# A change to a kernel

A Trainium2 kernel in raw Bass for eight cores. Each change is traced through the code before it is run; then its result is given, and at the end why.

## The inputs

From the reference program:

~~~python
D_MODEL = 2048
BATCH = 1
SEQ = 256
DEPTH = 1
GRID_W = 64
NA_HEADS = 16
NA_HEAD_DIM = 64
NA_WIDTH = NA_HEADS * NA_HEAD_DIM
NA_WIN_R = 8
NA_WIN_C = 16
GLA_HEADS = 4
GLA_DK = D_MODEL // (2 * GLA_HEADS)
GLA_DV = D_MODEL // GLA_HEADS
GLA_K = GLA_HEADS * GLA_DK
GLA_V = GLA_HEADS * GLA_DV
GLA_GATE_RANK = 16
GLA_TAU = 16.0
GLA_CHUNK = 64
PEER_HEADS = 8
PEER_NKEYS = 128
PEER_N = PEER_NKEYS * PEER_NKEYS
PEER_DKEY = 256
PEER_TOPK = 16
PEER_BLOCK = 128
PLE_DIM = 256
LN_EPS = 1e-5
DEEPNORM_ALPHA = (2.0 * DEPTH) ** 0.25
DEEPNORM_BETA = (8.0 * DEPTH) ** -0.25
IN_SPLITS = (NA_WIDTH, NA_WIDTH, NA_WIDTH, GLA_K, GLA_K, GLA_V, GLA_V, GLA_GATE_RANK, GLA_GATE_RANK, D_MODEL, D_MODEL)
IN_WIDTH = sum(IN_SPLITS)
IN_SPLIT_POINTS = tuple(int(c) for c in np.cumsum(IN_SPLITS)[:-1])
kernel_name = 'hybrid_natten_gla_peer_encoder'
_drawn_inputs = setup_inputs
def setup_inputs(seed: int = 0) -> dict:
    key = jax.random.key(seed)
    ks = jax.random.split(key, 25)
    def nrm(k, shape, scale):
        return jax.random.normal(k, shape, jnp.float32) * scale
    L, D = DEPTH, D_MODEL
    return {
        'x': nrm(ks[0], (BATCH, SEQ, D), 1.0),
        'p': nrm(ks[1], (L, BATCH, SEQ, PLE_DIM), 1.0),
        'ln_emb_g': 1.0 + nrm(ks[2], (D,), 0.02),
        'ln_emb_b': nrm(ks[3], (D,), 0.02),
        'w_in': nrm(ks[4], (L, D, IN_WIDTH), D ** -0.5),
        'b_in': nrm(ks[5], (L, IN_WIDTH), 0.01),
        'na_rpb': nrm(ks[6], (L, NA_HEADS, 2 * NA_WIN_R - 1, 2 * NA_WIN_C - 1), 0.1),
        'gla_gk_up_f': nrm(ks[7], (L, GLA_GATE_RANK, GLA_K), GLA_GATE_RANK ** -0.5),
        'gla_gk_bias_f': nrm(ks[8], (L, GLA_K), 0.01),
        'gla_gk_up_b': nrm(ks[9], (L, GLA_GATE_RANK, GLA_K), GLA_GATE_RANK ** -0.5),
        'gla_gk_bias_b': nrm(ks[10], (L, GLA_K), 0.01),
        'gla_norm_g': 1.0 + nrm(ks[11], (L, GLA_DV), 0.02),
        'w_proj_a': nrm(ks[12], (L, NA_WIDTH, D), NA_WIDTH ** -0.5),
        'w_proj_b': nrm(ks[13], (L, GLA_V, D), GLA_V ** -0.5),
        'w_out': nrm(ks[14], (L, D, D), DEEPNORM_BETA * D ** -0.5),
        'ln_a_g': 1.0 + nrm(ks[15], (L, D), 0.02),
        'ln_a_b': nrm(ks[16], (L, D), 0.02),
        'peer_wq': nrm(ks[17], (L, D, PEER_HEADS * PEER_DKEY), D ** -0.5),
        'peer_sub_keys': nrm(ks[18], (L, PEER_HEADS, 2, PEER_NKEYS, PEER_DKEY // 2), (PEER_DKEY // 2) ** -0.5),
        'peer_u': nrm(ks[19], (L, PEER_N, D), D ** -0.5),
        'peer_v': nrm(ks[20], (L, PEER_N, D), DEEPNORM_BETA),
        'w_ple': nrm(ks[21], (L, PLE_DIM, D), DEEPNORM_BETA * PLE_DIM ** -0.5),
        'w_ple_gate': nrm(ks[22], (L, D, D), D ** -0.5),
        'ln_b_g': 1.0 + nrm(ks[23], (L, D), 0.02),
        'ln_b_b': nrm(ks[24], (L, D), 0.02),
    }
def setup_inputs(seed=0):
    import zlib
    import numpy as np
    out = dict(_drawn_inputs(seed))
    spreads = {}
    factors = {'b_in': 2.969,
     'na_rpb': 2.956,
     'gla_gk_bias_f': 8.0,
     'gla_gk_bias_b': 8.0,
     'gla_norm_g': 3.68,
     'ln_b_g': 2.88,
     'ln_b_b': 2.837}
    for name, (base, spread) in spreads.items():
        noise = np.random.default_rng([zlib.crc32(name.encode()), seed]).standard_normal(out[name].shape)
        drawn = base * np.exp(spread * noise) if base else spread * noise
        out[name] = jnp.asarray(drawn.astype(out[name].dtype))
    for name, factor in factors.items():
        out[name] = (out[name] * factor).astype(out[name].dtype)
    return out
~~~

## The kernel

This version passes the check below. Parts that the changes do not touch are left out, as marked.

~~~python
from contextlib import ExitStack
import concourse.bass as bass
from concourse import mybir
CORES = 8
P = 128
D = 2048
T = 256
OWN = T // CORES
KC = D // P
FOLD = P // OWN
FW = D // FOLD
BLOCKS = T // P
NA_HEADS, NA_DIM, GRID_W, WIN_R, WIN_C = 16, 64, 64, 8, 16
NA_W = NA_HEADS * NA_DIM
GLA_HEADS, DK, DV, RANK, TAU = 4, 256, 512, 16, 16.0
GLA_K = GLA_HEADS * DK
KB = GLA_K // P
PEER_HEADS, NKEYS, TOPK = 8, 128, 16
HP = 2 * PEER_HEADS
SLOTS = PEER_HEADS * TOPK * OWN // P
PLE = 256
EPS = 1e-5
ALPHA = 2.0 ** 0.25
LOWEST = -3.0e38
MASKED = -1.0e30
DECAY_W = T + OWN
NEAR_COLS = OWN + WIN_C // 2
NEAR = T // GRID_W * NEAR_COLS
FAR = NEAR - P
FAR_V = NA_W // FOLD
C_NQ, C_NK, C_NV = 0, NA_W, 2 * NA_W
C_GQ, C_GK = 3 * NA_W, 3 * NA_W + GLA_K
C_GV = C_GK + GLA_K
C_GG = C_GV + D
C_LR = C_GG + D
C_GA = C_LR + 2 * RANK
C_GB = C_GA + D
RING = 9
TILE = D
HEAVY = {"gk": T, "nk": NEAR, "nv": NEAR}
SHARE = {"gk": 9, "nk": 5, "nv": 5}
SPREAD = ("gq", "nq", "gg", "ga", "gb", "gv", "pb")
LATE = ("pa", "wo", "wq", "pg", "ple")
TILES_OF = {"gq": 8, "nq": 8, "gk": 8, "nk": 8, "nv": 8, "gg": KC, "ga": KC, "gb": KC, "gv": KC, "pa": NA_W // P,
            "pb": KC, "wo": KC, "wq": KC, "pg": KC, "ple": PLE // P}
LEAD, TRAIL = 10, 10
IN_COLS = {"gq": C_GQ, "nq": C_NQ, "gk": C_GK, "nk": C_NK, "nv": C_NV, "gg": C_GG, "ga": C_GA, "gb": C_GB, "gv": C_GV}
IN_AT = {m: sum(TILES_OF[n] for n in list(IN_COLS)[:i]) for i, m in enumerate(IN_COLS)}
def _stream():
    lights = [(m, k) for m in SPREAD for k in range(TILES_OF[m])]
    heavies = [(m, k) for m in HEAVY for k in range(TILES_OF[m])]
    order, done, share = [], 0, 0
    for m, k in heavies:
        upto = LEAD + share * (len(lights) - TRAIL - LEAD) // sum(SHARE[n] for n, _ in heavies)
        order += lights[done:upto] + [(m, k)]
        done, share = upto, share + SHARE[m]
    order += lights[done:] + [(m, k) for m in LATE for k in range(TILES_OF[m])]
    for at, tile in ((2, ("rank", 0)), (4, ("up", 0)), (8, ("up", 1))):
        order.insert(at, tile)
    return order
STREAM = _stream()
AT = {tile: n for n, tile in enumerate(STREAM)}
DONE = {m: AT[m, n - 1] + 1 for m, n in TILES_OF.items()}
GATHERS = len(STREAM)
ROWS_RING = 6
TURN = 9
U_RING = 2 + ROWS_RING
V_RING = U_RING + (RING - ROWS_RING) + 2
LIGHT = SPREAD + LATE + ("y",)
LIGHT_AT = {m: n for n, m in enumerate(LIGHT)}
LIGHT_BANK = {m: 4 + n % 2 for n, m in enumerate(LIGHT)}
SHORT = (["gq_t", "nq_t", "att", "att_t", "h_own", "row_sums"] +
         [f"att_h{n}" for n in range(KC // 4)] +
         ["norm", "na_s0", "na_s1", "na_p0", "na_p1", "o_t", "na_out", "na_out_t", "m_t", "a_sum", "a_var", "h2_t"] +
         [f"rows{n}" for n in range(FOLD)] +
         ["pq_t", "key_scores", "b_sum", "b_var"])
SHORT_AT = {name: n for n, name in enumerate(SHORT)}
FOLDED = ["a_g", "a_b", "b_g", "b_b", "norm", "gg", "ga", "gb", "gv", "q"]
V_GAIN, V_SHIFT = 0, KC
V_GK = 2 * KC
V_NK = V_GK + KB
V_NV = V_NK + KB
V_RANK = V_NV + KB
V_COLS = V_RANK + 1
K_IOTA = 0
K_PART = K_IOTA + P
K_VEC = K_PART + 1
K_MASK = K_VEC + V_COLS
K_COLS = K_MASK + 2 * BLOCKS * OWN
class Line:
    def __init__(self, eng, sem, nop=False):
        self.eng, self.sem, self.n, self.nop = eng, sem, 0, nop
    def step(self, ins):
        self.n += 1
        ins.then_inc(self.sem, 1)
        self.eng.wait_ge(self.sem, self.n)
        if self.nop:
            self.eng.nop(nofuse=True)
def encoder_layer(nc, x_in, consts, folded, na_bias, w_in, w_rank, decay_up,
                  w_proj_a, w_proj_b, w_out, p_t, w_ple, peer_wq, keys, w_ple_gate, peer_u, peer_v, out):
    F32, U32, BF16 = mybir.dt.float32, mybir.dt.uint32, mybir.dt.bfloat16
    ALU, ACT, AX = mybir.AluOpType, mybir.ActivationFunctionType, mybir.AxisListType
    with ExitStack() as ctx:
        def sb(name, cols, dt=F32):
            return ctx.enter_context(nc.sbuf_tensor(name, [P, cols], dt))
        def sem(name):
            return ctx.enter_context(nc.semaphore(name))
        ring = sb("weight_ring", RING * TILE)
        const = sb("constants", K_COLS)
        made = sb("tables", 3 * P)
        fold = sb("folded_tables", 3 * FW)
        xn = sb("x_normed", BLOCKS * D)
        h_t = sb("h_features", KC * T)
        logs = sb("decay_logs", 2 * BLOCKS * GLA_K)
        decay = sb("decays", 2 * KB * DECAY_W)
        k_t = sb("keys_by_feature", KB * T)
        bias = sb("na_bias_table", 4 * NEAR)
        gq = sb("gla_q", DK)
        nq = sb("na_q", 256)
        gq_t = sb("gla_q_t", DK)
        nq_t = sb("na_q_t", 256)
        att = sb("gla_att", BLOCKS * P)
        att_b = sb("gla_att_back", BLOCKS * P)
        rank_t = sb("rank_t", T)
        y_t = sb("na_out_t", KB * OWN)
        row_sums = sb("att_row_sums", P)
        group_sums = sb("att_group_sums", P)
        h_own = sb("h_own", FW)
        silu = sb("gla_gate", FW)
        sig_a = sb("sig_a", FW)
        sig_b = sb("sig_b", FW)
        tmp = sb("folded_tmp", FW)
        cur = sb("folded_sum", FW)
        h2 = sb("h2_own", FW)
        rest = sb("residual2", FW)
        t_a = sb("transposed_a", FW)
        t_b = sb("transposed_b", FW)
        p_own = sb("p_t_own", PLE // P * OWN)
        ones = sb("ones", P)
        eps = sb("eps", 1)
        w_sel = sb("expert_weight_sel", SLOTS * OWN)
        ln_st = sb("norm_stats", BLOCKS * 4 * 6)
        ln_mv = sb("norm_mean_var", 2 * BLOCKS)
        ln_sd = sb("norm_std", 2 * BLOCKS)
        ln_shift = sb("norm_shift", 1)
        small = sb("small", 32)
        hidden = sb("hidden", 3 * SLOTS)
        gate = sb("expert_gate", SLOTS)
        experts = sb("expert_index", SLOTS, U32)
        experts_v = sb("expert_index_once", SLOTS, U32)
        pick = sb("picks_by_token", 8 * OWN)
        pick_u = sb("pick_ranks", 3 * OWN, U32)
        rank_u = sb("expert_ranks", 3 * P, U32)
        small_b = sb("rank_tables", 7 * P, BF16)
        top_i = sb("top_index", 4 * TOPK, U32)
        pair_p = sb("pair_pos", 2 * TOPK, U32)
        ranks = sb("pair_ranks", 4 * TOPK, U32)
        logs_abs = decay[:, 0:2 * BLOCKS * GLA_K]
        att_h = decay[:, 0:KC * P]
        na_v = logs[:, 0:NA_W + FAR_V]
        na_s = logs[:, 2 * NA_W:2 * NA_W + 4 * NEAR]
        na_pt = logs[:, 3 * NA_W:3 * NA_W + 5 * P]
        key_t = xn[:, 0:HP * NKEYS]
        rows = xn[:, D:2 * D]
        scores = h_t[:, 0:4 * NKEYS]
        score_rest = h_t[:, 512:1024]
        pairs = h_t[:, 1024:1536]
        pair_rest = h_t[:, 1536:2048]
        match = h_t[:, 2048:2560]
        top_v = h_t[:, 2560:2624]
        top_f = h_t[:, 2624:2688]
        pair_v = h_t[:, 2688:2720]
        ranks_f = h_t[:, 2720:2784]
        row_col = h_t[:, 2784:2848]
        gate_sum = h_t[:, 2848:2852]
        row_of = decay[:, 0:D].bitcast(BF16)
        col_of = logs[:, 0:D].bitcast(BF16)
        row_t = k_t[:, 0:D].bitcast(BF16)
        place_of = decay[:, 0:OWN * P]
        tile_of = logs[:, D:2 * D]
        tile_w = logs[:, 0:OWN * SLOTS]
        looked = h_t[:, 0:OWN // 2 * P]
        held, held_t, total, above, ident_b, rank_hi, rank_lo = (small_b[:, n * P:(n + 1) * P] for n in range(7))
        row_p, col_p, id_p, rank_p, tile_p, line_p, w_p, spare_p = (pick[:, n * OWN:(n + 1) * OWN] for n in range(8))
        ps = ctx.enter_context(nc.psum_tensor("psum", [P, 8 * FW], F32))
        def bank(n, a=0, b=FW, p0=0, p1=P):
            return ps[p0:p1, n * FW + a:n * FW + b]
        vec = const[:, K_VEC:K_VEC + V_COLS]
        ident, same, group = (made[:, n * P:(n + 1) * P] for n in range(3))
        token = same[:, 0:OWN]
        iota = const[:, K_IOTA:K_IOTA + TOPK]
        iota_all = const[:, K_IOTA:K_IOTA + P]
        iota_tile = const[:, K_IOTA:K_IOTA + SLOTS]
        def mask(d):
            a = K_MASK + d * BLOCKS * OWN
            m = const[:, a:a + BLOCKS * OWN].rearrange("p (j i) -> p j i", j=BLOCKS)
            return m.unsqueeze(2).to_broadcast([P, BLOCKS, GLA_HEADS, OWN])
        def near_of(k):
            return logs[:, k * P:(k + 1) * P]
        def far_of(k):
            a = 2688 + k * FAR if k < 12 else 3712 + (k - 12) * FAR
            return logs[:, a:a + FAR]
        def decay_by_block(d):
            return decay[:, d * KB * DECAY_W:(d + 1) * KB * DECAY_W].rearrange("p (f c) -> p f c", c=DECAY_W)
        def scanned_by_block(d):
            return logs[:, d * KB * T:(d + 1) * KB * T].rearrange("p (f t) -> p f t", t=T)
        def folded_table(name, a=0, b=FW):
            n = FOLDED.index(name)
            return 32 * (n % 4), n // 4 * FW + a, n // 4 * FW + b
        def column(at):
            return vec[:, at:at + 1]
        def slot(pos, a=0, b=TILE, p0=0, p1=P):
            s = pos % RING * TILE
            return ring[p0:p1, s + a:s + b]
        def rows_place(n):
            return n % U_RING if n < SLOTS else (U_RING + n - SLOTS) % V_RING
        def rows_slot(n, a=0, b=TILE):
            homes = ([xn[:, 0:D], h_t[:, D:2 * D]] + [slot(GATHERS + i) for i in range(ROWS_RING)] +
                     [slot(GATHERS + i) for i in range(ROWS_RING, RING)] + [k_t[:, 0:D], h_t[:, 0:D]])
            return homes[rows_place(n)][:, a:b]
        def rows_count(n):
            return sum(rows_place(i) == rows_place(n) for i in range(n + 1))
        landed = [sem(f"tile_landed_{n}") for n in range(RING)]
        gathered = [sem(f"rows_gathered_{n}") for n in range(V_RING)]
        x_landed = [sem(f"x_landed_{n}") for n in range(BLOCKS)]
        consts_landed, fold_landed, tables_made, own_landed, keys_landed = (sem(n) for n in (
            "consts_landed", "folded_landed", "tables_made", "own_landed", "keys_landed"))
        tile_used, hidden_done, rows_used = sem("tile_used"), sem("hidden_done"), sem("rows_used")
        consts_set = sem("consts_set")
        dve_line, act_line, top_line = sem("dve_line"), sem("act_line"), sem("top_line")
        emb_var, emb_std, emb_shift = sem("emb_var"), sem("emb_std"), sem("emb_shift")
        normed = [sem("normed_0"), sem("normed_1")]
        turned, feat_act, feat_dve = sem("x_turned"), sem("features_act"), sem("features_dve")
        rank_taken, z_min, z_abs = (sem(n) for n in ("rank_taken", "z_min", "z_abs"))
        log_done, logs_ready, decayed = sem("log_done"), sem("logs_ready"), sem("decayed")
        logs_scanned, exponents_ready, decay_taken = sem("logs_scanned"), sem("exponents_ready"), sem("decay_taken")
        same_run_set, near_ready = sem("same_run_set"), sem("near_ready")
        short_done = sem("short_done")
        short_taken = [sem("short_taken_6"), sem("short_taken_7")]
        light_taken = [sem("light_taken_4"), sem("light_taken_5")]
        heavy_act, heavy_dve = sem("all_tokens_taken_act"), sem("all_tokens_taken_dve")
        att_ready, sums_ready, shift_ready = sem("att_ready"), sem("row_sums_ready"), sem("att_shift_ready")
        gg_sig, a_sig, b_sig, rms_done = (sem(n) for n in ("gla_gate_sig", "sig_a_ready", "sig_b_ready", "rms_done"))
        na_max, na_exp, na_probs = sem("na_max"), sem("na_exp"), sem("na_probs")
        gains_done = sem("gains_done")
        merged, ln_square, h2_ready, out_ready = (sem(n) for n in (
            "merged", "ln_square", "h2_ready", "out_ready"))
        ple_sig, rest_ready, gates_shifted, gates_exp = (sem(n) for n in (
            "ple_sig", "residual2_ready", "gates_shifted", "gates_exp"))
        experts_ready, gelu_done, weights_ready = sem("experts_ready"), sem("gelu_done"), sem("expert_weights_ready")
        picks_coded, counted, held_ready, held_turned = (sem(n) for n in (
            "picks_coded", "experts_counted", "experts_held", "held_turned"))
        held_taken, picks_turned, picks_taken, ranked = (sem(n) for n in (
            "held_taken", "picks_turned", "picks_taken", "experts_ranked"))
        ranks_split, looked_up, lookup_taken, placed = (sem(n) for n in (
            "ranks_split", "ranks_looked_up", "lookup_taken", "picks_placed"))
        listed, once_ready, weights_placed, weights_moved = (sem(n) for n in (
            "experts_listed", "experts_once_ready", "weights_placed", "weights_moved"))
        out_stored = sem("out_stored")
        def short_bank(name):
            return 6 + SHORT_AT[name] % 2
        def wait_short(eng, name):
            eng.wait_ge(short_done, SHORT_AT[name] + 1)
        def wait_short_taken(eng, name):
            n = SHORT_AT[name]
            eng.wait_ge(short_taken[n % 2], n // 2 + 1)
        def wait_light_taken(eng, m):
            n = LIGHT_AT[m]
            eng.wait_ge(light_taken[n % 2], n // 2 + 1)
        emitted = []
        def short_free(pe, name):
            n = SHORT_AT[name]
            emitted.append(name)
            assert len(emitted) == n + 1
            if n >= 2:
                pe.wait_ge(short_taken[n % 2], n // 2)
        block = ctx.enter_context(nc.Block())
        @block.sync
        def _(sp):
            def source(m, k):
                whole = {"pa": w_proj_a, "pb": w_proj_b, "wo": w_out, "wq": peer_wq, "pg": w_ple_gate, "ple": w_ple}
                if m in whole:
                    return slot(AT[m, k]), whole[m][k * P:(k + 1) * P, :]
                if m in IN_AT:
                    return slot(AT[m, k]), w_in[IN_AT[m] + k]
                if m == "rank":
                    return slot(AT[m, k], 0, KC * 2 * RANK), w_rank
                return slot(AT[m, k], 0, GLA_K, 32 * k, 32 * k + RANK + 1), decay_up[k]
            for tt in range(BLOCKS):
                sp.dma_start(xn[:, tt * D:(tt + 1) * D], x_in[tt]).then_inc(x_landed[tt], 16)
            sp.dma_start(const[:], consts).then_inc(consts_landed, 16)
            for r in range(4):
                sp.dma_start(fold[32 * r:32 * r + FOLD, :], folded[r]).then_inc(fold_landed, 16)
            for pos, (m, k) in enumerate(STREAM):
                if pos >= RING:
                    sp.wait_ge(tile_used, pos - RING + 1)
                dst, src = source(m, k)
                sp.dma_start(dst, src).then_inc(landed[pos % RING], 16)
            sp.wait_ge(out_ready, 1)
            sp.dma_start(out, tmp[:]).then_inc(out_stored, 16)
            sp.wait_ge(out_stored, 16)
        @block.gpsimd
        def _(pool):
            pool.wait_ge(tile_used, AT["gk", 0])
            pool.dma_start(bias[:], na_bias).then_inc(own_landed, 16)
            pool.dma_start(p_own[:], p_t).then_inc(own_landed, 16)
            pool.wait_ge(decay_taken, 5)
            pool.wait_ge(feat_act, 4)
            pool.wait_ge(feat_dve, 4)
            for k in range(KC):
                h = h_t[:, k * T:(k + 1) * T].rearrange("p (r c) -> p r c", c=GRID_W)
                pool.tensor_copy(near_of(k).rearrange("p (r c) -> p r c", c=OWN), h[:, :, 0:OWN]).then_inc(near_ready, 1)
                pool.tensor_copy(far_of(k).rearrange("p (r c) -> p r c", c=NEAR_COLS - OWN), h[:, :, OWN:NEAR_COLS]).then_inc(near_ready, 1)
            wait_short(pool, f"att_h{KC // 4 - 1}")
            pool.dma_start(key_t, keys).then_inc(keys_landed, 16)
            pool.wait_ge(experts_ready, 1)
            for n in range(2 * SLOTS):
                g = n % SLOTS
                if n < SLOTS:
                    if n == 1:
                        pool.wait_ge(picks_coded, 1)
                    elif 2 <= n < U_RING:
                        pool.wait_ge(tile_used, GATHERS + n - 2 - RING + 1)
                    elif n >= U_RING:
                        pool.wait_ge(hidden_done, n - U_RING + 1)
                    pool.indirect_dma_start(
                        out=rows_slot(n), out_offset=None, in_=peer_u,
                        in_offset=bass.IndirectOffsetOnAxis(ap=experts[:, g:g + 1], axis=0),
                    ).then_inc(gathered[rows_place(n)], 16)
                    continue
                if g == 0:
                    pool.wait_ge(once_ready, 1)
                if g < RING - ROWS_RING:
                    pool.wait_ge(tile_used, GATHERS + ROWS_RING + g - RING + 1)
                elif g == RING - ROWS_RING:
                    pool.wait_ge(looked_up, OWN // 4)
                elif g == RING - ROWS_RING + 1:
                    pool.wait_ge(lookup_taken, OWN // 4)
                elif g < V_RING:
                    pool.wait_ge(hidden_done, SLOTS - V_RING + g + 1)
                else:
                    pool.wait_ge(rows_used, g - V_RING + 1)
                pool.indirect_dma_start(
                    out=rows_slot(n), out_offset=None, in_=peer_v,
                    in_offset=bass.IndirectOffsetOnAxis(ap=experts_v[:, g:g + 1], axis=0),
                    bounds_check=NKEYS * NKEYS - 1, oob_is_err=False,
                ).then_inc(gathered[rows_place(n)], 16)
        @block.tensor
        def _(pe):
            def mm(dst, lhs, rhs, start, stop):
                return pe.matmul(dst, lhs, rhs, start=start, stop=stop, skip_group_check=True)
            def spread(dst, name, a=0, b=FW, stop=True):
                p, a, b = folded_table(name, a, b)
                return mm(dst, group[p:p + FOLD, :], fold[p:p + FOLD, a:b], True, stop)
            def arrive(pos):
                pe.wait_ge(landed[pos % RING], 16 * (pos // RING + 1))
            pe.wait_ge(tables_made, 1)
            for tt in range(BLOCKS):
                pe.wait_ge(normed[tt], 1)
                for c in range(KC):
                    a = tt * D + c * P
                    ins = pe.transpose(bank(c // 2, c % 2 * T + tt * P, c % 2 * T + (tt + 1) * P), xn[:, a:a + P], ident)
                    if tt == BLOCKS - 1 and c % 4 == 3:
                        ins.then_inc(turned, 1)
            pe.wait_ge(feat_act, 4)
            pe.wait_ge(feat_dve, 4)
            pe.wait_ge(fold_landed, 16 * 4)
            pe.wait_ge(consts_set, 1)
            def low_rank():
                arrive(AT["rank", 0])
                for k in range(KC):
                    for d in range(2):
                        a = (2 * k + d) * RANK
                        ins = mm(bank(0, 0, T, 32 * d, 32 * d + RANK), slot(AT["rank", 0], a, a + RANK),
                                 h_t[:, k * T:(k + 1) * T], k == 0, k == KC - 1)
                ins.then_inc(tile_used, 1)
            def expand(d):
                if d == 0:
                    pe.wait_ge(rank_taken, 1)
                else:
                    pe.wait_ge(z_abs, 1)
                arrive(AT["up", d])
                r = slice(32 * d, 32 * d + RANK + 1)
                for fb in range(KB):
                    o = fb % 2 * T
                    ins = mm(bank(fb // 2, o, o + T), slot(AT["up", d], fb * P, (fb + 1) * P, r.start, r.stop), rank_t[r, :],
                             True, True)
                ins.then_inc(tile_used, 1)
            def own_columns(c):
                return lambda k: h_t[:, k * T:k * T + OWN]
            def blocks_of(t):
                return lambda c: lambda k: t[:, k % 4 * P + k // 4 * OWN:k % 4 * P + (k // 4 + 1) * OWN]
            def light(m, k, lhs, table):
                pos, b = AT[m, k], LIGHT_BANK[m]
                wide = m not in ("gq", "nq")
                width = FW if wide else FW // 2
                per = 1 if wide else 2
                if k == 0:
                    if LIGHT_AT[m] >= 2:
                        wait_light_taken(pe, LIGHT[LIGHT_AT[m] - 2])
                    if m == "gv":
                        p, a, z = folded_table("gv")
                        mm(bank(b), group_sums[p:p + FOLD, :], fold[p:p + FOLD, a:z], True, False)
                    elif table is not None:
                        spread(bank(b, 0, width), *table, stop=False)
                arrive(pos)
                last = k == TILES_OF[m] - 1
                for j in range(per):
                    for c in range(FOLD):
                        a = j * (D // 2) + c * width
                        ins = mm(bank(b, 0, width, OWN * c, OWN * (c + 1)), lhs(c)(per * k + j), slot(pos, a, a + width),
                                 table is None and k == 0, last and j == per - 1)
                ins.then_inc(tile_used, 1)
            def by_row(kk):
                return h_t[:, kk * T:(kk + 1) * T].rearrange("p (r c) -> p r c", c=GRID_W)
            def by_near(t):
                return t.rearrange("p (r c) -> p r c", c=NEAR_COLS)
            def heavy(m, k):
                pos, tokens = AT[m, k], HEAVY[m]
                if k == 0:
                    n = list(HEAVY).index(m)
                    if n > 0:
                        pe.wait_ge(heavy_act, n)
                        pe.wait_ge(heavy_dve, n)
                    else:
                        pe.wait_ge(z_abs, 2)
                arrive(pos)
                if m == "nv" and k == 0:
                    pe.wait_ge(near_ready, 2 * KC)
                for j in range(2):
                    kk, last = 2 * k + j, k == 7 and j == 1
                    if m == "nv":
                        for n in range(2):
                            a = j * (D // 2) + n * FW
                            mm(bank(n), near_of(kk), slot(pos, a, a + FW), kk == 0, last)
                        for q in range(FOLD):
                            a = j * (D // 2) + q * FAR_V
                            ins = mm(bank(2, 0, FAR_V, FAR * q, FAR * (q + 1)), far_of(kk),
                                     slot(pos, a, a + FAR_V), kk == 0, last)
                        continue
                    for fb in range(KB):
                        a, o = j * (D // 2) + fb * P, fb % 2 * T
                        if m == "nk":
                            dst, src = by_near(bank(fb // 2, o, o + tokens)), by_row(kk)[:, :, 0:NEAR_COLS]
                        else:
                            dst, src = bank(fb // 2, o, o + tokens), h_t[:, kk * T:kk * T + tokens]
                        ins = mm(dst, slot(pos, a, a + P), src, kk == 0 and fb % 2 == 0, last)
                ins.then_inc(tile_used, 1)
            def turn(name, src, blocks, dst=None):
                b = short_bank(name)
                short_free(pe, name)
                for n in range(blocks):
                    ins = pe.transpose(bank(b, n * P, (n + 1) * P), src[:, n * P:(n + 1) * P], ident)
                ins.then_inc(short_done, 1)
            def gla_att():
                pe.wait_ge(decayed, 1)
                pe.wait_ge(consts_landed, 16)
                b = short_bank("att")
                short_free(pe, "att")
                for d in range(2):
                    for kb in range(2):
                        for h in range(GLA_HEADS):
                            a = (d * KB + 2 * h + kb) * DECAY_W
                            ins = mm(bank(b, d * T, (d + 1) * T, OWN * h, OWN * (h + 1)), decay[:, a + T:a + T + OWN],
                                     decay[:, a:a + T], kb == 0, kb == 1)
                ins.then_inc(short_done, 1)
            def att_turned():
                wait_short_taken(pe, "att")
                short_free(pe, "att_t")
                for d in range(2):
                    for jb in range(BLOCKS):
                        o = (jb * 2 + d) * P
                        ins = pe.transpose(bank(short_bank("att_t"), o, o + P), tmp[:, d * T + jb * P:d * T + (jb + 1) * P],
                                           ident)
                ins.then_inc(short_done, 1)
            def att_row_sums():
                pe.wait_ge(att_ready, 1)
                short_free(pe, "row_sums")
                for jb in range(BLOCKS):
                    ins = mm(bank(short_bank("row_sums"), 0, P), ones[:], att[:, jb * P:(jb + 1) * P], jb == 0, jb == BLOCKS - 1)
                ins.then_inc(short_done, 1)
            def att_of_h(n):
                name = f"att_h{n}"
                short_free(pe, name)
                for q in range(4):
                    for jb in range(BLOCKS):
                        a = jb * D + (4 * n + q) * P
                        ins = mm(bank(short_bank(name), q * P, (q + 1) * P), xn[:, a:a + P], att[:, jb * P:(jb + 1) * P],
                                 jb == 0, jb == BLOCKS - 1)
                ins.then_inc(short_done, 1)
            def own_rows():
                short_free(pe, "h_own")
                for j in range(KC // FOLD):
                    for c in range(FOLD):
                        k = j + c * (KC // FOLD)
                        ins = mm(bank(short_bank("h_own"), j * P, (j + 1) * P, OWN * c, OWN * (c + 1)),
                                 h_t[:, k * T:k * T + OWN], ident, True, True)
                ins.then_inc(short_done, 1)
            def short_table(job, name):
                short_free(pe, job)
                spread(bank(short_bank(job)), name).then_inc(short_done, 1)
            def na_scores(e):
                name = f"na_s{e}"
                pe.wait_ge(heavy_act, 2)
                pe.wait_ge(heavy_dve, 2)
                wait_short_taken(pe, "nq_t")
                short_free(pe, name)
                r = slice(64 * e, 64 * e + 64)
                for b in range(2):
                    for c in range(FOLD):
                        ins = mm(bank(short_bank(name), b * NEAR, (b + 1) * NEAR, OWN * c, OWN * (c + 1)),
                                 nq_t[r, b * P + c * OWN:b * P + (c + 1) * OWN],
                                 k_t[r, (2 * c + b) * T:(2 * c + b) * T + NEAR], True, True)
                ins.then_inc(short_done, 1)
            def na_turn(jb):
                name = f"na_p{jb}"
                pe.wait_ge(na_probs, 1)
                short_free(pe, name)
                n = short_bank(name)
                for g in range(4):
                    a = g * NEAR
                    if jb == 0:
                        ins = pe.transpose(bank(n, g * P, (g + 1) * P), na_s[:, a:a + P], ident)
                        continue
                    for c in range(FOLD):
                        r = slice(OWN * c, OWN * (c + 1))
                        ins = mm(bank(n, g * OWN, (g + 1) * OWN, r.start, r.stop), na_s[r, a + P:a + NEAR], ident[r, r],
                                 True, True)
                ins.then_inc(short_done, 1)
            def na_values():
                wait_short_taken(pe, "na_p0")
                wait_short_taken(pe, "na_p1")
                pe.wait_ge(heavy_act, 3)
                pe.wait_ge(heavy_dve, 3)
                short_free(pe, "na_out")
                n = short_bank("na_out")
                def head(g, c):
                    return bank(n, g * NA_DIM, (g + 1) * NA_DIM, OWN * c, OWN * (c + 1))
                for g in range(4):
                    for c in range(FOLD):
                        h, p = 4 * c + g, (g % 2 * 2 + g // 2) * P + c * OWN
                        mm(head(g, c), na_pt[:, p:p + OWN], na_v[:, h * NA_DIM:(h + 1) * NA_DIM], g == 0, False)
                for g in range(4):
                    for c in range(FOLD):
                        r, f = slice(FAR * c, FAR * (c + 1)), 4 * P + (g % 2 * 2 + g // 2) * OWN
                        v = NA_W + g * NA_DIM
                        ins = mm(head(g, c), na_pt[r, f:f + OWN], na_v[r, v:v + NA_DIM], False, True)
                ins.then_inc(short_done, 1)
            def na_out_turned():
                wait_short_taken(pe, "na_out")
                turn("na_out_t", nq, 2)
            def final_gains():
                spread(bank(0), "a_g")
                spread(bank(1), "a_b").then_inc(gains_done, 1)
            def last_gains():
                pe.wait_ge(lookup_taken, OWN // 4)
                spread(bank(2), "b_g")
                spread(bank(3), "b_b").then_inc(gains_done, 1)
            def by_token(t, n, a=0):
                return t[:, a + n * P:a + (n + 1) * P]
            def count_experts():
                pe.wait_ge(picks_coded, 1)
                for t in range(OWN):
                    ins = mm(bank(0, 0, P), by_token(row_of, t), by_token(col_of, t), t == 0, t == OWN - 1)
                ins.then_inc(counted, 1)
            def turn_picks():
                for n in range(OWN // 4):
                    if n >= 3:
                        pe.wait_ge(picks_taken, n - 2)
                    for t in range(4):
                        ins = mm(bank(1 + n % 3, t * P, (t + 1) * P), by_token(row_of, 4 * n + t), ident_b, True, True)
                    ins.then_inc(picks_turned, 1)
            def rank_experts():
                pe.wait_ge(held_ready, 1)
                mm(bank(0, P, 2 * P), held, ident_b, True, True).then_inc(held_turned, 1)
                pe.wait_ge(held_taken, 1)
                mm(bank(0, 2 * P, 3 * P), held_t, above, True, False)
                mm(bank(0, 2 * P, 3 * P), above, total, False, True).then_inc(ranked, 1)
            def look_up():
                pe.wait_ge(ranks_split, 1)
                pe.wait_ge(picks_taken, OWN // 4)
                for n in range(OWN // 4):
                    if n >= 3:
                        pe.wait_ge(lookup_taken, n - 2)
                    for t in range(4):
                        dst = bank(1 + n % 3, t * P, (t + 1) * P)
                        mm(dst, by_token(row_t, 4 * n + t), rank_hi, True, False)
                        ins = mm(dst, by_token(row_t, 4 * n + t), rank_lo, False, True)
                    ins.then_inc(looked_up, 1)
            def list_experts():
                pe.wait_ge(placed, 1)
                for t in range(OWN):
                    ins = mm(bank(0, 3 * P, 3 * P + 2 * SLOTS), by_token(place_of, t),
                             tile_of[:, t * 2 * SLOTS:(t + 1) * 2 * SLOTS], t == 0, t == OWN - 1)
                ins.then_inc(listed, 1)
            def place_weights():
                pe.wait_ge(weights_placed, 1)
                for t in range(OWN):
                    ins = mm(bank(0, t * SLOTS, (t + 1) * SLOTS), by_token(place_of, t),
                             tile_w[:, t * SLOTS:(t + 1) * SLOTS], True, True)
                    if t % 16 == 15:
                        ins.then_inc(weights_moved, 1)
            def add_groups(name, col):
                short_free(pe, name)
                mm(bank(short_bank(name), 0, 1), same, small[:, col:col + 1], True, True).then_inc(short_done, 1)
            def norm_sums(x, m, n):
                wait_light_taken(pe, m)
                add_groups(f"{x}_sum", 0)
                pe.wait_ge(ln_square, n)
                add_groups(f"{x}_var", 2)
            def repeat_rows(c):
                name = f"rows{c}"
                short_free(pe, name)
                r = slice(OWN * c, OWN * (c + 1))
                mm(bank(short_bank(name)), same[r, :], h2[r, :], True, True).then_inc(short_done, 1)
            def key_scores():
                wait_short_taken(pe, "pq_t")
                pe.wait_ge(keys_landed, 16)
                short_free(pe, "key_scores")
                n = short_bank("key_scores")
                for q in range(4):
                    for c in range(FOLD):
                        ins = mm(bank(n, q * NKEYS, (q + 1) * NKEYS, OWN * c, OWN * (c + 1)),
                                 t_b[:, q * P + c * OWN:q * P + (c + 1) * OWN],
                                 key_t[:, (4 * c + q) * NKEYS:(4 * c + q + 1) * NKEYS], True, True)
                ins.then_inc(short_done, 1)
            def gq_turned():
                wait_light_taken(pe, "gq")
                turn("gq_t", gq, 2)
            def nq_turned():
                wait_light_taken(pe, "nq")
                turn("nq_t", nq, 2)
            def o_turned():
                wait_light_taken(pe, "gv")
                turn("o_t", tmp, 4)
            def pq_turned():
                wait_light_taken(pe, "wq")
                turn("pq_t", tmp, 4)
            after = {n: [] for n in range(len(STREAM))}
            first = AT["up", 1] + 6
            after[first + 2 * KB].append(gq_turned)
            after[first + 2 * KB + 1].append(nq_turned)
            first = AT["gk", 7] + 8
            after[first].append(gla_att)
            after[first + 1].append(att_turned)
# ... lines 646 to 649 left out
            after[first + 10].append(lambda: short_table("norm", "norm"))
            first = AT["nk", 7] + 3
            for n in range(2):
                after[first + n].append(lambda n=n: na_scores(n))
                after[first + 6 + n].append(lambda n=n: na_turn(n))
            first = AT["nv", 7] + 2
            after[first + 2].append(na_values)
            after[first + 3].append(na_out_turned)
            after[first + 4].append(final_gains)
            for c in range(FOLD):
                after[AT["wq", 2 + 2 * c]].append(lambda c=c: repeat_rows(c))
            after[AT["pg", 0]].append(pq_turned)
            after[AT["pg", 1]].append(key_scores)
            after[AT["pg", 12]].append(count_experts)
            after[AT["pg", 13]].append(turn_picks)
            after[AT["pg", 14]].append(rank_experts)
            after[AT["pg", 15]].append(look_up)
            after[AT["ple", 1]] += [last_gains, list_experts]
            weight_of = {"gq": (own_columns, ("q", 0, 256)), "nq": (own_columns, ("q", 256, 512)),
                         "gg": (own_columns, ("gg",)), "ga": (own_columns, ("ga",)), "gb": (own_columns, ("gb",)),
# ... lines 670 to 673 left out
                         "ple": (lambda c: lambda k: p_own[:, k * OWN:(k + 1) * OWN], None)}
            for pos, (m, k) in enumerate(STREAM):
                if k == 0 and m not in HEAVY:
                    if m == "gv":
# ... lines 678 to 695 left out
                if m == "rank":
                    low_rank()
                elif m == "up":
                    expand(k)
                elif m in HEAVY:
                    heavy(m, k)
                else:
                    lhs, table = weight_of[m]
                    light(m, k, lhs, table)
                for short in after[pos]:
                    short()
            wait_light_taken(pe, LIGHT[LIGHT_AT["y"] - 2])
# ... lines 708 to 718 left out
        def _(act):
            line = Line(act, act_line)
            def taken(name, ins):
                ins.then_inc(short_taken[SHORT_AT[name] % 2], 1)
            def copy_short(name, dst, a=0, b=FW):
                wait_short(act, name)
                taken(name, act.activation(dst, bank(short_bank(name), a, b), ACT.Copy))
# ... lines 726 to 735 left out
            for g in range(4):
# ... lines 737 to 740 left out
                ins.then_inc(feat_act, 1)
            act.wait_ge(tile_used, AT["rank", 0] + 1)
            for d in range(2):
                r = slice(32 * d, 32 * d + RANK)
                ins = act.activation(rank_t[r, :], bank(0, 0, T, r.start, r.stop), ACT.Identity, bias=vec[r, V_RANK:V_RANK + 1])
            ins.then_inc(rank_taken, 1)
            half = BLOCKS * GLA_K
            for d in range(2):
                act.wait_ge(z_min, d + 1)
# ... lines 750 to 758 left out
            def take_light(m, dst, func, scale=1.0, width=FW):
                act.wait_ge(tile_used, DONE[m])
                return act.activation(dst, bank(LIGHT_BANK[m], 0, width), func, scale=scale)
            def light_out(m, ins):
                ins.then_inc(light_taken[LIGHT_AT[m] % 2], 1)
# ... lines 764 to 778 left out
            def take_heavy(m, at, dst, step, tokens):
                act.wait_ge(tile_used, DONE[m])
                for fb in range(KB // 2):
                    o = fb % 2 * T
                    ins = act.activation(dst[:, fb * step:fb * step + tokens], bank(fb // 2, o, o + tokens),
                                         ACT.Identity, bias=column(at + fb))
                ins.then_inc(heavy_act, 1)
# ... lines 786 to 810 left out
            def norm_spread(x):
                name = f"{x}_var"
                wait_short_taken(act, f"{x}_sum")
                act.activation(tmp[:], cur[:], ACT.Square, bias=small[:, 1:2], accum_out=small[:, 2:3]).then_inc(ln_square, 1)
                wait_short(act, name)
                ins = act.activation(small[:, 3:4], bank(short_bank(name), 0, 1), ACT.Sqrt, bias=eps[:], scale=1.0 / D)
                taken(name, ins)
# ... lines 818 to 843 left out
        def _(dve):
            line = Line(dve, dve_line)
            def taken(name, ins):
                ins.then_inc(short_taken[SHORT_AT[name] % 2], 1)
# ... lines 848 to 888 left out
            for g in range(4):
# ... lines 890 to 893 left out
                ins.then_inc(feat_dve, 1)
            half = BLOCKS * GLA_K
            for d in range(2):
                dve.wait_ge(tile_used, AT["up", d] + 1)
                dve.tensor_scalar(logs[:, d * half:(d + 1) * half], ps[:, 0:half], 0.0, None, ALU.min).then_inc(z_min, 1)
            dve.wait_ge(z_min, 2)
# ... lines 900 to 924 left out
            def light_out(m, ins):
                ins.then_inc(light_taken[LIGHT_AT[m] % 2], 1)
            def take_heavy(m, at, dst, step, tokens):
                dve.wait_ge(tile_used, DONE[m])
                for fb in range(KB // 2, KB):
                    o = fb % 2 * T
                    ins = dve.tensor_scalar(dst[:, fb * step:fb * step + tokens], bank(fb // 2, o, o + tokens),
                                            column(at + fb), None, ALU.add)
                ins.then_inc(heavy_dve, 1)
# ... lines 934 to 953 left out
            def heads(x):
                return x[:].rearrange("p (j h i) -> p j h i", j=BLOCKS, h=GLA_HEADS)
# ... lines 956 to 1050 left out
            def best16(x, left, values, index):
                top.step(dve.max(values[:, 0:8], x))
                top.step(dve.max_index(index[:, 0:8], values[:, 0:8], x))
                top.step(dve.match_replace(left, values[:, 0:8], x, LOWEST))
                top.step(dve.max(values[:, 8:16], left))
                top.step(dve.max_index(index[:, 8:16], values[:, 8:16], left))
# ... lines 1057 to 1096 left out
            def spread_by(x, n):
                return x.unsqueeze(2).to_broadcast([P, OWN, n])
            def along(x, n):
                return x.unsqueeze(1).to_broadcast([P, OWN, n])
            def by_token(t, n):
                return t.rearrange("p (t n) -> p t n", n=n)
            def code_picks():
                dve.tensor_copy(ident_b, ident)
                dve.tensor_scalar(above, iota_all, const[:, K_PART:K_PART + 1], None, ALU.is_gt)
                dve.transpose(row_p, row_col[:, 0:2 * TOPK])
                line.step(dve.transpose(col_p, row_col[:, 2 * TOPK:4 * TOPK]))
                dve.scalar_tensor_tensor(out=id_p, in0=row_p, scalar=float(NKEYS), in1=col_p, op0=ALU.mult, op1=ALU.add)
                dve.tensor_tensor(by_token(row_of, P), along(iota_all, P), spread_by(row_p, P), ALU.is_equal)
                dve.tensor_tensor(by_token(col_of, P), along(iota_all, P), spread_by(col_p, P),
                                  ALU.is_equal).then_inc(picks_coded, 1)
            def hold_experts():
                dve.wait_ge(counted, 1)
                line.step(dve.tensor_scalar(held, bank(0, 0, P), 1.0, None, ALU.min))
                line.step(dve.tensor_reduce(small[:, 26:27], held, AX.X, ALU.add))
                dve.tensor_scalar(total, ones[:], small[:, 26:27], None, ALU.mult).then_inc(held_ready, 1)
            def split_ranks():
                dve.wait_ge(ranked, 1)
                line.step(dve.tensor_copy(rank_u[:, 0:P], bank(0, 2 * P, 3 * P)))
                dve.tensor_scalar(rank_u[:, P:2 * P], rank_u[:, 0:P], SLOTS - 1, None, ALU.bitwise_and)
                line.step(dve.tensor_scalar(rank_u[:, 2 * P:3 * P], rank_u[:, 0:P], (P - 1) * SLOTS, None, ALU.bitwise_and))
                dve.tensor_copy(rank_lo, rank_u[:, P:2 * P])
                dve.tensor_copy(rank_hi, rank_u[:, 2 * P:3 * P]).then_inc(ranks_split, 1)
            def take_ranks(n):
                dve.wait_ge(looked_up, n + 1)
                if n >= 4:
                    dve.wait_ge(lookup_taken, n - 3)
                for t in range(4):
                    at = 4 * n + t
                    ins = dve.scalar_tensor_tensor(out=looked[:, at % 16 * P:(at % 16 + 1) * P], in0=bank(1 + n % 3, t * P, (t + 1) * P), scalar=1.0,
                                                   in1=col_of[:, at * P:(at + 1) * P], op0=ALU.mult, op1=ALU.mult,
                                                   accum_out=rank_p[:, at:at + 1])
                ins.then_inc(lookup_taken, 1)
# ... lines 1134 to 1145 left out
            def code_tiles():
                line.step(dve.tensor_tensor(tiles[:, :, SLOTS:2 * SLOTS], along(iota_tile, SLOTS), spread_by(tile_p, SLOTS),
                                            ALU.is_equal))
                dve.tensor_tensor(tiles[:, :, 0:SLOTS], tiles[:, :, SLOTS:2 * SLOTS], spread_by(id_p, SLOTS), ALU.mult)
            def code_places(n):
                t = slice(n * OWN // 2, (n + 1) * OWN // 2)
                ins = dve.tensor_tensor(by_token(place_of, P)[:, t], along(iota_all, P)[:, t], spread_by(line_p, P)[:, t],
                                        ALU.is_equal)
                if n == 1:
                    ins.then_inc(placed, 1)
            def take_list():
                dve.wait_ge(listed, 1)
                ids, times = bank(0, 3 * P, 3 * P + SLOTS), bank(0, 3 * P + SLOTS, 3 * P + 2 * SLOTS)
                line.step(dve.tensor_scalar(spare_p, times, 1.0, None, ALU.max))
                line.step(dve.reciprocal(spare_p, spare_p))
                line.step(dve.tensor_tensor(spare_p, spare_p, ids, ALU.mult))
                line.step(dve.tensor_scalar(rank_p, times, 0.5, 4.0 * NKEYS * NKEYS, ALU.is_lt, ALU.mult))
                dve.scalar_tensor_tensor(out=experts_v[:], in0=spare_p, scalar=0.25, in1=rank_p, op0=ALU.add,
                                         op1=ALU.add).then_inc(once_ready, 1)
# ... lines 1165 to 1167 left out
            def residual():
                wait_light_taken(dve, "pg")
                dve.wait_ge(tile_used, DONE["ple"])
                line.step(dve.tensor_tensor(rest[:], sig_a[:], bank(LIGHT_BANK["ple"]), ALU.mult))
                line.step(dve.scalar_tensor_tensor(out=rest[:], in0=h2[:], scalar=ALPHA, in1=rest[:], op0=ALU.mult,
                                                   op1=ALU.add))
            def expert_weights():
                dve.wait_ge(gelu_done, 2)
                w = hidden[:, 2 * SLOTS:3 * SLOTS]
                line.step(dve.tensor_tensor(w, hidden[:, SLOTS:2 * SLOTS], gate[:], ALU.mult))
                line.step(dve.transpose(w_p, w))
                dve.tensor_tensor(by_token(tile_w, SLOTS), tiles[:, :, SLOTS:2 * SLOTS], spread_by(w_p, SLOTS),
                                  ALU.mult).then_inc(weights_placed, 1)
                dve.wait_ge(weights_moved, 2)
                dve.tensor_copy(w_sel[:].rearrange("p (g t) -> p t g", t=OWN)[:, 16:32],
                                bank(1).rearrange("p (t g) -> p t g", g=SLOTS)).then_inc(weights_ready, 1)
            def hidden_of(g):
                dve.wait_ge(gathered[rows_place(g)], 16 * rows_count(g))
                dve.scalar_tensor_tensor(out=rows_slot(g), in0=rows_slot(g), scalar=1.0, in1=rows, op0=ALU.mult, op1=ALU.mult,
                                         accum_out=hidden[:, g:g + 1]).then_inc(hidden_done, 1)
# ... lines 1188 to 1202 left out
def _own_tokens(core):
    import numpy as np
    first = core * OWN
    down = first % GRID_W >= GRID_W // 2
    order = (first + OWN - 1 - np.arange(T) if down else first + np.arange(T)) % T
    own, near = order[:OWN], order.reshape(T // GRID_W, GRID_W)[:, :NEAR_COLS]
    near = np.concatenate([near[:, :OWN].ravel(), near[:, OWN:].ravel()])
    start = np.clip(own % GRID_W - WIN_C // 2, 0, GRID_W - WIN_C)
    assert start.min() >= near.min() % GRID_W and start.max() + WIN_C - 1 <= near.max() % GRID_W
    return own, order, near, down
# ... lines 1213 to 1224 left out
def _shared(a):
    import numpy as np
    w, b = a["w_in"][0], a["b_in"][0]
    q = np.concatenate([b[C_GQ:C_GQ + GLA_K].reshape(FOLD, -1), b[C_NQ:C_NQ + NA_W].reshape(FOLD, -1)], axis=1)
    tables = {"a_g": a["ln_a_g"], "a_b": a["ln_a_b"],
              "b_g": a["ln_b_g"], "b_b": a["ln_b_b"], "norm": np.tile(a["gla_norm_g"].reshape(-1), FOLD),
# ... lines 1231 to 1244 left out
def _of_core(a, core):
# ... lines 1246 to 1257 left out
    w, b = a["w_in"][0], a["b_in"][0]
    w_rank = np.zeros((D, 2 * RANK), w.dtype)
    up = np.zeros((2, RANK + 1, GLA_K), w.dtype)
    vectors = np.zeros((P, V_COLS), b.dtype)
    for d, name in enumerate(("b", "f") if down else ("f", "b")):
        at = C_LR + (name == "b") * RANK
        w_rank[:, RANK * d:RANK * (d + 1)] = w[:, at:at + RANK]
        vectors[32 * d:32 * d + RANK, V_RANK] = b[at:at + RANK]
        up[d, :RANK] = a["gla_gk_up_" + name][0]
        up[d, RANK] = a["gla_gk_bias_" + name][0]
    vectors[:, V_GAIN:V_GAIN + KC] = a["ln_emb_g"].reshape(KC, P).T
    vectors[:, V_SHIFT:V_SHIFT + KC] = a["ln_emb_b"].reshape(KC, P).T
    vectors[:, V_GK:V_GK + KB] = b[C_GK:C_GK + GLA_K].reshape(KB, P).T
    vectors[:, V_NK:V_NK + KB] = b[C_NK:C_NK + NA_W].reshape(KB, P).T
    vectors[:, V_NV:V_NV + KB] = b[C_NV:C_NV + NA_W].reshape(KB, P).T
    return {"decay_up": up,
            "w_rank": w_rank.reshape(KC, P, 2 * RANK).transpose(1, 0, 2).reshape(P, KC * 2 * RANK),
            "x_in": x[order].reshape(BLOCKS, P, D),
            "consts": _constants(core, vectors), "na_bias": table,
            "p_t": a["p"][0, 0][own].T.reshape(PLE // P, P, OWN).transpose(1, 0, 2).reshape(P, PLE // P * OWN)}
def kernel(**inputs):
# ... lines 1279 to 1285 left out
    args = {n: nc.dram_tensor(n, v.shape, mybir.dt.from_np(v.dtype), kind="ExternalInput").ap()
            for n, v in maps[0].items()}
    out = nc.dram_tensor("out", (P, FW), mybir.dt.float32, kind="ExternalOutput").ap()
# ... lines 1289 to 1295 left out
~~~

## The check

Each version is built for the chip and then run in the instruction-level simulator with its race detector on. The run must end, and the outputs must be finite and agree with the reference within bounds. A version can fail by a data race, a semaphore race, a deadlock, NaN or inf, wrong values, a read of memory that it has not written, or a refusal by the build. The simulator fills memory that was never written with NaN and refuses most reads of bytes that still belong to an earlier tile.

## Change 1, to the kernel above

~~~diff
--- before.py
+++ after.py
@@ -227,6 +227,7 @@
             "consts_landed", "folded_landed", "tables_made", "own_landed", "keys_landed"))
         tile_used, hidden_done, rows_used = sem("tile_used"), sem("hidden_done"), sem("rows_used")
         consts_set = sem("consts_set")
+        up_bias_landed = [sem("up_bias_landed_0"), sem("up_bias_landed_1")]
         dve_line, act_line, top_line = sem("dve_line"), sem("act_line"), sem("top_line")
         emb_var, emb_std, emb_shift = sem("emb_var"), sem("emb_std"), sem("emb_shift")
         normed = [sem("normed_0"), sem("normed_1")]
@@ -285,7 +286,7 @@
                     return slot(AT[m, k]), w_in[IN_AT[m] + k]
                 if m == "rank":
                     return slot(AT[m, k], 0, KC * 2 * RANK), w_rank
-                return slot(AT[m, k], 0, GLA_K, 32 * k, 32 * k + RANK + 1), decay_up[k]
+                return slot(AT[m, k], 0, GLA_K, 32 * k, 32 * k + RANK), decay_up[k, 0:RANK]
             for tt in range(BLOCKS):
                 sp.dma_start(xn[:, tt * D:(tt + 1) * D], x_in[tt]).then_inc(x_landed[tt], 16)
             sp.dma_start(const[:], consts).then_inc(consts_landed, 16)
@@ -294,6 +295,9 @@
             for pos, (m, k) in enumerate(STREAM):
                 if pos >= RING:
                     sp.wait_ge(tile_used, pos - RING + 1)
+                if m == "up":
+                    r = 32 * k + RANK
+                    sp.dma_start(slot(pos, 0, GLA_K, r, r + 1), decay_up[k, RANK:RANK + 1]).then_inc(up_bias_landed[k], 16)
                 dst, src = source(m, k)
                 sp.dma_start(dst, src).then_inc(landed[pos % RING], 16)
             sp.wait_ge(out_ready, 1)
@@ -380,6 +384,7 @@
                 else:
                     pe.wait_ge(z_abs, 1)
                 arrive(AT["up", d])
+                pe.wait_ge(up_bias_landed[d], 16)
                 r = slice(32 * d, 32 * d + RANK + 1)
                 for fb in range(KB):
                     o = fb % 2 * T
~~~

### Trace

1. The diff, in order.
   - Hunk 1 adds two semaphores, `up_bias_landed_0` and `up_bias_landed_1`.
   - Hunk 2 shortens the "up" tile's DMA from 17 partitions to 16: destination `slot(pos, 0, 1024, 32k, 32k+16)`, source `decay_up[k, 0:RANK]`.
   - Hunk 3 adds an SP DMA of the remaining row, partition `32k+16`, into the same ring slot, with 16 on `up_bias_landed[k]`.
   - Hunk 4 adds `pe.wait_ge(up_bias_landed[d], 16)` in `expand`.

2. Shapes and coverage. `decay_up` is built by `up = np.zeros((2, RANK + 1, GLA_K))`, so it is (2, 17, 1024). For k=0 the main DMA moves [16, 1024] into partitions 0..15, and the new DMA moves `decay_up[0, 16:17]`, [1, 1024], into partition 16. For k=1 the partitions are 32..47 and 48. Together they cover `32k` to `32k + RANK`, with no gap and no overlap. Row 16 on the DRAM side is the gate bias, `up[d, RANK] = a["gla_gk_bias_" + name][0]`, which stays on the row that the matmul reads against `rank_t[32d+16]`. Neither count nor meaning shifts.

3. Is a one-partition DMA starting at partition 16 or 48 legal? The destination is SBUF and the source DRAM, both with a contiguous last dim of 4096 bytes and no cast. Here the 32-partition start values concern the matmul's operands, not the DMA's, and the matmul operand still starts at 0 or 32 with 17 rows. The Trainium skill's DMA page lets the access patterns' slowest non-unit dims set the number of engines, and says that only the full 16 means all data landed. Both DMAs carry 16 and both waits ask for a whole multiple. The 4-byte data starts at a multiple of 4. Legal.

4. Stream positions. `_stream` inserts rank at 2, up 0 at 4 and up 1 at 8, in rising order, so none is moved afterwards: AT["up",0]=4 and AT["up",1]=8. Both are below RING=9, so SP needs no `tile_used` wait, and their slots 4 and 8 are on their first use. In byte terms slot 4 covers columns 8192..10239 of `weight_ring`, and the bias row takes 8192..9215 on partition 16. Does any earlier DMA write there? Positions 0..3 use slots 0..3, and positions 5..7 use slots 5..7. None does.

5. Reuse of the slot. Position 13 (slot 4) waits `tile_used >= 5`; position 17 (slot 8) waits for 9. Could its 128-partition load overtake the bias DMA? `tile_used` is raised once per tile by the PE in stream order. The fifth increment is on the last matmul of `expand(0)`, which comes after `pe.wait_ge(up_bias_landed[0], 16)`. The reuse is therefore behind both the landing and the reads of the bias row. The ninth is on `expand(1)`, behind `up_bias_landed[1]`. Later rings (22, 31, and the expert rows) follow the same chain. Closed by the wait in hunk 4.

6. First read. `expand(d)` reads `slot(AT["up", d], fb*P, (fb+1)*P, 32d, 32d+17)` for fb=0..7. `arrive(4)` waits `landed[4] >= 16` and `arrive(8)` waits `landed[8] >= 16`; these cover 16 rows. The two DMAs are not ordered with each other. The separate wait covers the seventeenth row before fb=0. No NaN fill and no race remains.

7. Can a wait be met by the wrong increment? Each `up_bias_landed[k]` gets exactly one DMA of 16 and one wait for 16. `landed[4]` still gets 16 at position 4 and its next 16 only at 13, behind `tile_used >= 5`. The bias does not share `landed`, so the formula `16 * (pos // RING + 1)` is still right.

8. Deadlock? SP issues the bias DMA before the main one with no wait of its own, at positions 4 and 8, neither of which waits. PE's new waits therefore rest on nothing PE must do first. The `r` assigned in SP's loop is not read by `source`, and the `fold` loop has finished with it. Only `m == "up"` enters the branch, so k is 0 or 1.

9. Resources. The printed semaphore names come to little over a hundred with the two added, against the 256 on the core, of which some are reserved. The new names repeat no printed one. No SBUF or PSUM is added. The left-out lines hold other reads that the diff leaves alone.

10. Weighing. The riskiest new access is the PE's read of partition `32d+16` of slots 4 and 8, and with it the overwrite at positions 13 and 17. `pe.wait_ge(up_bias_landed[d], 16)` closes both, since `tile_used` for the tile follows it. No fault was found, and the values are the same bytes as before; the forecast is a pass.

Verdict before the run: it passes the check (chance of passing: 95 in 100).

### Result

The version passed the check. It also gave the right result on a Trainium2 chip.

## Why change 1 passed

A near version failed with a semaphore race:

~~~text
SemaphoreRace: PE (I-821) waits for semaphore $133 up_bias_landed >= 16, which can be met by SP (I-63) (incremented it to 16) and also by SP (I-68) (incremented it to 32): on hardware the wait may pass after either.
~~~

From that version to this one:

~~~diff
--- before.py
+++ after.py
@@ -228,5 +228,5 @@
         tile_used, hidden_done, rows_used = sem("tile_used"), sem("hidden_done"), sem("rows_used")
         consts_set = sem("consts_set")
-        up_bias_landed = sem("up_bias_landed")
+        up_bias_landed = [sem("up_bias_landed_0"), sem("up_bias_landed_1")]
         dve_line, act_line, top_line = sem("dve_line"), sem("act_line"), sem("top_line")
         emb_var, emb_std, emb_shift = sem("emb_var"), sem("emb_std"), sem("emb_shift")
@@ -298,5 +298,5 @@
                 if m == "up":
                     r = 32 * k + RANK
-                    sp.dma_start(slot(pos, 0, GLA_K, r, r + 1), decay_up[k, RANK:RANK + 1]).then_inc(up_bias_landed, 16)
+                    sp.dma_start(slot(pos, 0, GLA_K, r, r + 1), decay_up[k, RANK:RANK + 1]).then_inc(up_bias_landed[k], 16)
                 dst, src = source(m, k)
                 sp.dma_start(dst, src).then_inc(landed[pos % RING], 16)
@@ -385,5 +385,5 @@
                     pe.wait_ge(z_abs, 1)
                 arrive(AT["up", d])
-                pe.wait_ge(up_bias_landed, 16 * (d + 1))
+                pe.wait_ge(up_bias_landed[d], 16)
                 r = slice(32 * d, 32 * d + RANK + 1)
                 for fb in range(KB):
~~~

The place most likely to break is the seventeenth row of each "up" tile. It now arrives by its own DMA, which counts on `up_bias_landed[k]`. `expand(d)` reads rows `32 * d` to `32 * d + RANK`, so it needs both completions. `pe.wait_ge(up_bias_landed[d], 16)` supplies the second: one DMA adds 16 to that semaphore and one wait asks for 16, so nothing else can meet it. That wait also precedes the matmul whose `tile_used` increment lets the ring slot be reloaded.

The near version put both bias DMAs on one `up_bias_landed`. SP issues them at stream positions 4 and 8 with nothing between that holds the second until the first has been consumed. The message states the result: PE's wait for 16 "can be met by SP (I-63) (incremented it to 16) and also by SP (I-68) (incremented it to 32)". The Trainium skill's DMA page gives the rule: a DMA's 16 is posted piecemeal by engines that finish independently, so with two DMAs in flight on one semaphore, early completions of the second can fill the count while the first row is still missing. One semaphore per in-flight DMA, as the lines indexed by `[k]` and `[d]` have it, removes that.

The trace in hindsight. The forecast was right. Step 7 decided it: each `up_bias_landed[k]` has one DMA of 16 and one wait for 16, which is exactly what the near version lacked. Step 6 closed the unordered pair of DMAs, and step 5 the reload of slots 4 and 8 at positions 13 and 17. Recounted, positions 2, 4 and 8 for "rank" and the two "up" tiles hold, as do 1024 columns, partitions 16 and 48, and bytes of 4096 per row. The result bears out step 3's answer on a one-partition DMA starting at partition 16 or 48: it builds, and the chip gave the right result. Step 9's total also holds: the printed declarations, with the two added, come to 103 semaphores against the 256 on the core, of which some are reserved.

To carry over. When a change splits one load into two DMAs, check that every reader is behind the landing of both, and that two such DMAs that can be in flight together never share a semaphore whose smaller count is waited for.
